# A change to a kernel

A Trainium2 kernel in raw Bass. Each change is traced through the code before it is run; then its result is given, and at the end why.

## The inputs

From the reference program:

~~~python
D_MODEL = 1024
BATCH = 1
SEQ = 256
DEPTH = 2
GRID_W = 64
CTX_LEN = 256
N_HEADS = 8
N_KV_HEADS = 2
HEAD_DIM = 64
GROUP = N_HEADS // N_KV_HEADS
ATTN_W = N_HEADS * HEAD_DIM
KV_W = N_KV_HEADS * HEAD_DIM
CONV_W = D_MODEL // 2
CONV_K = 3
WINDOW = 128
BLOCK = 128
D_FF = 2816
ROPE_THETA = 10000.0
EPS = 1e-6
N_MOD = 9
NEG_INF = -1e30
PROJ_SIZES = (ATTN_W, KV_W, KV_W, CONV_W, CONV_W, CONV_W, D_MODEL, D_MODEL)
PROJ_W = ATTN_W + 2 * KV_W + 3 * CONV_W + 2 * D_MODEL
kernel_name = 'hybrid_dit_gqa_sink_shortconv_macaron'
_drawn_inputs = setup_inputs
def setup_inputs(seed: int = 0) -> dict:
    key = jax.random.key(seed)
    ks = jax.random.split(key, 20)
    def nrm(k, shape, scale):
        return jax.random.normal(k, shape, jnp.float32) * scale
    return {
        'x': nrm(ks[0], (BATCH, SEQ, D_MODEL), 1.0),
        'c': nrm(ks[1], (BATCH, D_MODEL), 1.0),
        'ctx': nrm(ks[2], (BATCH, CTX_LEN, D_MODEL), 1.0),
        'c_ctx': nrm(ks[3], (D_MODEL,), 1.0),
        'w_ada': nrm(ks[4], (DEPTH, D_MODEL, N_MOD * D_MODEL), 0.5 * D_MODEL ** -0.5),
        'b_ada': nrm(ks[5], (DEPTH, N_MOD * D_MODEL), 0.02),
        'norm_w': 1.0 + nrm(ks[6], (DEPTH, 3, D_MODEL), 0.02),
        'ffn1_wi': nrm(ks[7], (DEPTH, D_MODEL, 2 * D_FF), D_MODEL ** -0.5),
        'ffn1_wo': nrm(ks[8], (DEPTH, D_FF, D_MODEL), D_FF ** -0.5),
        'w_in': nrm(ks[9], (DEPTH, D_MODEL, PROJ_W), D_MODEL ** -0.5),
        'conv_w': nrm(ks[10], (DEPTH, CONV_K, CONV_W), CONV_K ** -0.5),
        'sink': nrm(ks[11], (DEPTH, N_HEADS), 0.5),
        'w_oa': nrm(ks[12], (DEPTH, ATTN_W, D_MODEL), ATTN_W ** -0.5),
        'w_ob': nrm(ks[13], (DEPTH, CONV_W, D_MODEL), CONV_W ** -0.5),
        'w_out': nrm(ks[14], (DEPTH, D_MODEL, D_MODEL), D_MODEL ** -0.5),
        'ffn2_wi': nrm(ks[15], (DEPTH, D_MODEL, 2 * D_FF), D_MODEL ** -0.5),
        'ffn2_wo': nrm(ks[16], (DEPTH, D_FF, D_MODEL), D_FF ** -0.5),
        'final_norm_w': 1.0 + nrm(ks[17], (D_MODEL,), 0.02),
    }
def setup_inputs(seed=0):
    import zlib
    import numpy as np
    out = dict(_drawn_inputs(seed))
    spreads = {}
    factors = {'ctx': 3.357, 'norm_w': 4.582, 'sink': 8.0, 'final_norm_w': 2.88}
    for name, (base, spread) in spreads.items():
        noise = np.random.default_rng([zlib.crc32(name.encode()), seed]).standard_normal(out[name].shape)
        drawn = base * np.exp(spread * noise) if base else spread * noise
        out[name] = __import__('jax').numpy.asarray(drawn.astype(out[name].dtype))
    for name, factor in factors.items():
        out[name] = (out[name] * factor).astype(out[name].dtype)
    return out
~~~

## The kernel

This version passes the check below. Parts that the changes do not touch are left out, as marked.

~~~python
from contextlib import ExitStack
import numpy as np
import concourse.bass as bass
from concourse import mybir
P = 128
F32 = mybir.dt.float32
F32R = mybir.dt.float32r
ALU = mybir.AluOpType
ACT = mybir.ActivationFunctionType
AX_X = mybir.AxisListType.X
D = 1024
DC = D // P
SEQ = 256
CTX = 256
TOK = SEQ + CTX
DEPTH = 2
NMOD = 9
HEADS, KV_HEADS, HD = 8, 2, 64
# ... lines 19 to 23 left out
DFF = 2816
FC = DFF // P
GROUPS = FC // 2
# ... lines 27 to 36 left out
RING = 4
PIECE = 8 * P
V_NORM, V_CONV, V_FIN, V_C = 0, 48, 72, 80
V_BADA = 96
NVEC = V_BADA + DEPTH * NMOD * DC
def shape_constants():
# ... lines 43 to 54 left out
    return np.concatenate([np.cos(ang), np.sin(ang), rot, np.eye(P), np.full((P, P), 1.0 / D),
                           np.where(k <= q, 0.0, NEG), np.where(k >= q, 0.0, NEG)], axis=1).astype(np.float32)
N_CONST = 2 * SEQ + 5 * P
WI_P, WO_P, OA_P, OB_P, OUT_P = 4 * GROUPS, FC, CC, CC, DC
UNITS = ["kv", "q0", "q1", "c0", "u0", "b0", "c1", "u1", "b1"] + [f"g{i}" for i in range(8)]
PROJ_P = 2 * len(UNITS)
ACT_UNITS = [u for u, k in enumerate(UNITS) if k[0] in "qkcg"]
DVE_UNITS = [u for u, k in enumerate(UNITS) if k[0] in "ub"]
def piece_plan():
    first, n, ways = {}, 0, []
    for l in range(DEPTH):
        for name, count in (("wi1", WI_P), ("wo1", WO_P), ("proj", PROJ_P), ("oa", OA_P), ("ob", OB_P),
                            ("out", OUT_P), ("wi2", WI_P), ("wo2", WO_P)):
            first[name, l] = n
            ways += [4 if name == "proj" and 2 <= j < 6 else 2 if name == "oa" else 1 for j in range(count)]
            n += count
    at, loaded = [0] * RING, []
    for j, w in enumerate(ways):
        at[j % RING] += 16 * w
# ... lines 74 to 80 stand in the diff
    return (m + 4) % 8
def build(nc, x, c, ctx, c_ctx, w_ada, b_ada, norm_w, ffn1_wi, ffn1_wo, w_in, conv_w, sink, w_oa, w_ob, w_out,
          ffn2_wi, ffn2_wo, final_norm_w, consts, out):
    stack = ExitStack()
    with stack:
        def sb(name, shape, dt=F32):
            return stack.enter_context(nc.sbuf_tensor(name, shape, dt))
        def sem(name):
# ... lines 89 to 96 stand in the diff
        wL = sb("wL", [P, RING, PIECE], F32R)
        T = sb("T", [P, 4, TOK])
        cst = sb("cst", [P, N_CONST])
        VT = sb("VT", [P, NVEC])
        mod = sb("mod", [P, DEPTH * NMOD, DC, 2])
        normA = sb("normA", [P, 3 * DEPTH, DC, 2])
        gateH = sb("gateH", [P, 3 * DEPTH, DC, 2])
        cact = sb("cact", [P, 2, DC])
        sinkP = sb("sinkP", [P, DEPTH * HEADS])
        sinkN = sb("sinkN", [P, DEPTH * HEADS])
# ... lines 107 to 109 left out
        with ExitStack() as r:
            adaA = r.enter_context(nc.sbuf_tensor("adaA", [P, 2, D], F32))
            with ExitStack() as s:
                GH = s.enter_context(nc.sbuf_tensor("GH", [P, FC, TOK], F32R))
                GL = s.enter_context(nc.sbuf_tensor("GL", [P, FC, TOK], F32R))
            with ExitStack() as s:
                s.enter_context(nc.sbuf_tensor("hidden_front", [P, FC - 4, TOK], F32))
                rowS = s.enter_context(nc.sbuf_tensor("rowS", [P, TOK], F32))
                s.enter_context(nc.sbuf_tensor("hidden_mid", [P, 3 + FC - 4, TOK], F32))
                adaB = s.enter_context(nc.sbuf_tensor("adaB", [P, 2, D], F32))
            with ExitStack() as s:
                s.enter_context(nc.sbuf_tensor("before_squares", [P, 36, TOK], F32))
                sqT = s.enter_context(nc.sbuf_tensor("sqT", [P, 4, TOK], F32))
            with ExitStack() as s:
                def mb(name, shape, dt=F32):
                    return s.enter_context(nc.sbuf_tensor(name, shape, dt))
                QH = mb("QH", [P, 4, TOK], F32R)
                QL = mb("QL", [P, 4, TOK], F32R)
                KH = mb("KH", [P, TOK], F32R)
                KL = mb("KL", [P, TOK], F32R)
                V32 = mb("V32", [P, TOK])
                VH = mb("VH", [P, 4, P], F32R)
                VL = mb("VL", [P, 4, P], F32R)
                YH = mb("YH", [P, CC, TOK], F32R)
                YL = mb("YL", [P, CC, TOK], F32R)
                GA = mb("GA", [P, DC, TOK])
                PTH = mb("PTH", [P, 3, TOK], F32R)
                PTL = mb("PTL", [P, 3, TOK], F32R)
                with ExitStack() as s2:
                    GB = s2.enter_context(nc.sbuf_tensor("GB", [P, DC, TOK], F32))
                cC = mb("cC", [P, 2, TOK])
                cU = mb("cU", [P, 2, 2, SEQ + 2])
                cY = mb("cY", [P, 2, TOK])
                ropeT = mb("ropeT", [P, 2, SEQ])
            with ExitStack() as s:
                xin = s.enter_context(nc.sbuf_tensor("xin", [P, 4, D], F32))
                vin = s.enter_context(nc.sbuf_tensor("vin", [P, 3, P], F32))
                ada0a = s.enter_context(nc.sbuf_tensor("ada0a", [P, 4, D], F32))
                s.enter_context(nc.sbuf_tensor("around_rows", [P, 9, P], F32))
                ada0b = s.enter_context(nc.sbuf_tensor("ada0b", [P, 8, D], F32))
            with ExitStack() as s:
                yout = s.enter_context(nc.sbuf_tensor("yout", [P, 2, D], F32))
# ... lines 152 to 158 stand in the diff
        hi_done = sem("hi_done")
        lo_done = sem("lo_done")
        w_used = sem("w_used")
        in_vec, in_x, in_c, in_sink = sem("in_vec"), sem("in_x"), sem("in_c"), sem("in_sink")
        ada0_loaded = [sem(f"ada0_loaded{i}") for i in range(4)]
        ada_loaded = [sem(f"ada_loaded{i}") for i in range(4)]
        ada_used = sem("ada_used")
# ... lines 166 to 169 left out
        ada_out = sem("ada_out")
        vec_T, vec_out, c_silu = sem("vec_T"), sem("vec_out"), sem("c_silu")
        x_T = sem("x_T")
# ... lines 173 to 198 left out
        T_AFTER = [TOK, TOK, TOK, TOK, TOK, SEQ, SEQ]
        T_NORM = [TOK, TOK, TOK, TOK, TOK, SEQ, SEQ]
# ... lines 201 to 211 left out
        def wait_chunk(eng, l, name, m):
# ... lines 213 to 215 left out
            else:
                pieces = {"wo1": WO_P, "oa": OA_P, "ob": OB_P, "out": OUT_P, "wo2": WO_P}[name]
                eng.wait_ge(w_used, FIRST[name, l] + pieces)
        squares = [T[:, m] for m in range(4)] + [sqT[:, m] for m in range(4)]
        SUM_TILES = (0, 1, 2, 4, 6)
        block = stack.enter_context(nc.Block())
        @block.sync
        def _(sp):
            sp.dma_start(vin[0:48, 0, :], norm_w.rearrange("l j (k p) -> (l j k) p", p=P)).then_inc(in_vec, 16)
            sp.dma_start(vin[V_CONV:72, 0, :], conv_w.rearrange("l j (k p) -> (l j k) p", p=P)).then_inc(in_vec, 16)
            sp.dma_start(vin[V_FIN:80, 0, :], final_norm_w.rearrange("(k p) -> k p", p=P)).then_inc(in_vec, 16)
            sp.dma_start(vin[V_C:88, 0, :], c.rearrange("b (k p) -> (b k) p", p=P)).then_inc(in_vec, 16)
            sp.dma_start(vin[88:96, 0, :], c_ctx.rearrange("(k p) -> k p", p=P)).then_inc(in_vec, 16)
# ... lines 229 to 242 stand in the diff
                else:
                    sp.wait_ge(lo_done, i * 4 + (n0 + j - RING + 1))
            def load_columns(n0, j, src, kh, col, i=0):
                slot_free(n0, j, i)
                s = (n0 + j) % RING
                sp.dma_start(raw[:, s, :].rearrange("p (k n) -> p k n", k=4),
                             src.rearrange("(k p) n -> p k n", p=P)[:, 4 * kh:4 * kh + 4, bass.ds(col, 2 * P)]
                             ).then_inc(loaded[s], 16)
            def load_rows(n0, j, src, k, i=0):
                slot_free(n0, j, i)
                s = (n0 + j) % RING
# ... lines 254 to 265 stand in the diff
                        load_rows(n0, j, wo, i * RING + j, i)
                for j in range(FC // RING * RING, FC):
                    load_rows(n0, j, wo, j)
            for l in range(DEPTH):
                ffn_loads(l, "1", ffn1_wi[l], ffn1_wo[l])
                n0 = FIRST["proj", l]
                wv = w_in[l].rearrange("(k p) n -> p k n", p=P)
                for u, kind in enumerate(UNITS[:9]):
                    i = int(kind[1]) if kind != "kv" else 0
                    for kh in range(2):
                        if kind[0] == "q":
                            n = n0 + 2 * u + kh
                            slot_free(n, 0)
                            dst = raw[:, n % RING, :].rearrange("p (k b r d) -> p k b r d", k=4, b=2, r=2)
                            for b in range(2):
                                for r in range(2):
                                    col = Q0 + (2 * i + b + 4 * r) * HD
                                    sp.dma_start(dst[:, :, b, r, :], wv[:, 4 * kh:4 * kh + 4, col:col + HD]
                                                 ).then_inc(loaded[n % RING], 16)
                        else:
                            col = {"k": K0, "b": B0, "c": C0, "u": U0}[kind[0]] + 2 * P * i
                            load_columns(n0 + 2 * u + kh, 0, w_in[l], kh, col)
                with sp.Fori(0, 4) as i:
                    for j in range(4):
                        load_columns(n0 + 18, j, w_in[l], j % 2, i * (4 * P) + (j // 2) * 2 * P + GA0, i)
                for b in range(4):
                    n = FIRST["oa", l] + b
                    slot_free(n, 0)
                    for r in range(2):
                        sp.dma_start(raw[r * HD:(r + 1) * HD, n % RING, :],
                                     w_oa[l, (b + 4 * r) * HD:(b + 4 * r + 1) * HD, :]).then_inc(loaded[n % RING], 16)
# ... lines 297 to 301 left out
            for tb in range(2):
                sp.wait_ge(fin_out, 2 * tb + 2)
                sp.dma_start(out[0, tb * P:(tb + 1) * P, :], yout[:, tb, :]).then_inc(stored, 16)
            sp.wait_ge(stored, 32)
        @block.gpsimd
        def _(pool):
            def load_ada(mi, k, base, i=None):
                l, j = mi
                need = 4 * base + k // 2 - 1
                if i is None:
                    wait(pool, ada_used, need)
                    src = w_ada[l, k * P:(k + 1) * P, j * D:(j + 1) * D]
                else:
# ... lines 315 to 321 stand in the diff
                load_ada((0, 2), k, 2)
            with pool.Fori(1, 7) as i:
                for k in range(DC):
                    load_ada((0, 2), k, 2, i)
            pool.wait_ge(m_lo, 8)
            with pool.Fori(0, NMOD) as i:
# ... lines 328 to 330 left out
        def _(pe):
            mm = nc.tensor.matmul
            def triple(dst, wa, wb, ra, rb, start, stop, group_check=True):
                kw = {} if group_check else {"skip_group_check": True}
                mm(dst, wa, ra, start=start, stop=False, **kw)
# ... lines 336 to 344 stand in the diff
                if p == 0:
                    if i is None:
                        wait(pe, row_out, base)
# ... lines 348 to 354 stand in the diff
                                  start=(p == 0), stop=(p == 3), skip_group_check=True)
                last.then_inc(ada_used, 1)
            def ada_turn(base, i=None):
                pe.wait_ge(row_out, base + 1 if i is None else i + (base + 1))
                if i is None:
                    wait(pe, ada_out, base)
                else:
                    pe.wait_ge(ada_out, i + base)
                for q in range(4):
                    last = nc.tensor.transpose(ps[6][:, q * P:(q + 1) * P], rowS[:, q * P:(q + 1) * P], ident)
                last.then_inc(ada_T, 1)
            def columns_piece(n0, j, banks, kh, t, i=0, v=None):
                s = (n0 + j) % RING
                pe.wait_ge(lo_done, i * 4 + (n0 + j + 1))
                for k in range(4):
                    kk = 4 * kh + k
                    ws = [slice(k * 2 * P + b * P, k * 2 * P + (b + 1) * P) for b in range(2)]
                    if v is not None:
                        pe.wait_ge(h_hi, h_count(v, kk))
                        for b, w in enumerate(ws):
                            mm(ps[banks + b][:, 0:t], wH[:, s, w], hH[:, kk, 0:t], start=(kk == 0), stop=False,
                               skip_group_check=True)
                            mm(ps[banks + b][:, 0:t], wL[:, s, w], hH[:, kk, 0:t], start=False, stop=False,
                               skip_group_check=True)
                        pe.wait_ge(h_lo, h_count(v, kk))
                        for b, w in enumerate(ws):
                            last = mm(ps[banks + b][:, 0:t], wH[:, s, w], hL[:, kk, 0:t], start=False,
                                      stop=(kk == DC - 1), skip_group_check=True)
                        continue
                    for b, w in enumerate(ws):
                        last = triple(ps[banks + b][:, 0:t], wH[:, s, w], wL[:, s, w], hH[:, kk, 0:t], hL[:, kk, 0:t],
                                      kk == 0, kk == DC - 1, False)
                last.then_inc(w_used, 1)
            def rows_piece(n0, j, k, ra, rb, t, start, stop, i=0, bank_wait=None):
                s = (n0 + j) % RING
                pe.wait_ge(lo_done, i * 4 + (n0 + j + 1))
                for m in range(DC):
                    if bank_wait is not None:
                        bank_wait(m)
                    last = triple(ps[bank_of(m)][:, 0:t], wH[:, s, m * P:(m + 1) * P], wL[:, s, m * P:(m + 1) * P],
                                  ra[:, bass.ds(k, 1), 0:t].rearrange("p a t -> p (a t)") if not isinstance(k, int) else ra[:, k, 0:t],
                                  rb[:, bass.ds(k, 1), 0:t].rearrange("p a t -> p (a t)") if not isinstance(k, int) else rb[:, k, 0:t],
# ... lines 397 to 399 left out
                last.then_inc(w_used, 1)
            def mean_squares(v):
                t = T_NORM[v]
                wait(pe, x_ready, x_count(v, 0))
                for i, m in enumerate(SUM_TILES):
# ... lines 405 to 416 left out
            def norm_pe(v):
                mean_squares(v)
                spread_roots(v)
            def ffn(f, v):
                l, name = f // 2, "12"[f % 2]
# ... lines 422 to 456 stand in the diff
                    pe.wait_ge(ada_out, ada0 + count)
                def bank_wait(m):
                    if m == 4:
                        pe.wait_ge(a_out, 2 * GROUPS * (f + 1))
                    if m == 6:
                        pe.wait_ge(g_silu, 2 * GROUPS * (f + 1))
                pe.wait_ge(g_lo, 2 * GROUPS * (f + 1) - 2)
                for j in range(RING):
                    rows_piece(n0, j, j, GH, GL, t, j == 0, False, bank_wait=bank_wait if j == 0 else None)
                with pe.Fori(1, FC // RING) as i:
                    for j in range(RING):
                        rows_piece(n0, j, i * RING + j, GH, GL, t, False, False, i)
                pe.wait_ge(g_lo, 2 * GROUPS * (f + 1))
                for j in range(FC // RING * RING, FC):
# ... lines 471 to 484 left out
            def scores(l, s):
# ... lines 486 to 490 left out
                for j in range(tiles(l)):
                    if s > 0:
                        pe.wait_ge(pt_lo, tile_count(l, s - 1, j))
                    for q in range(2 if j == 2 else 1):
# ... lines 495 to 497 left out
                        dst = ps[4 + j][:, 0:TOK] if j < 2 else ps[6][:, q * CTX:(q + 1) * CTX]
                        last = triple(dst, QH[rows, b, qs], QL[rows, b, qs], KH[rows, keys], KL[rows, keys], True, True)
                    last.then_inc(s_mm, 1)
            def transpose_probs(l, s):
                for j in range(tiles(l)):
                    pe.wait_ge(p_norm, tile_count(l, s, j))
                    for q in range(4):
                        src = T[:, j, q * P:(q + 1) * P] if j < 2 else \
# ... lines 506 to 508 left out
            def weigh_values(l, s):
# ... lines 510 to 512 left out
                for kb in range(4):
                    ks = slice(kb * P, (kb + 1) * P)
                    last = triple(ps[7][:, 0:SEQ].rearrange("p (t q) -> p t q", t=2), VH[:, kb, :], VL[:, kb, :],
                                  PTH[:, 0:2, ks], PTL[:, 0:2, ks], kb == 0, kb == 3)
                if l == 0:
                    for kb in range(2):
                        ks = slice(kb * CTX, (kb + 1) * CTX)
# ... lines 520 to 574 left out
            for m in range(DC):
                if m >= 4:
                    pe.wait_ge(x_ready, m - 3)
                for tb in range(4):
                    last = nc.tensor.transpose(ps[m % 4][:, tb * P:(tb + 1) * P], xin[:, tb, m * P:(m + 1) * P], ident)
                last.then_inc(x_T, 1)
            mean_squares(0)
            spread_roots(0)
# ... lines 583 to 592 stand in the diff
                mixers(l)
                norm_pe(3 * l + 2)
                ffn(2 * l + 1, 3 * l + 2)
                norm_pe(3 * l + 3)
            for m in range(DC):
                pe.wait_ge(fin_ready, m + 1)
# ... lines 599 to 602 left out
        def _(act):
            av = nc.scalar.activation
            def hi(n0, j=0, i=0):
                s = (n0 + j) % RING
                if n0 + j >= PIECES and isinstance(i, int):
                    return
                if isinstance(i, int):
                    act.wait_ge(loaded[s], LOADED[n0 + j + 4 * i])
                    wait(act, w_used, n0 + j + 4 * i - RING + 1)
                else:
                    act.wait_ge(loaded[s], i * 16 + LOADED[n0 + j])
                    act.wait_ge(w_used, i * 4 + (n0 + j - RING + 1))
                av(wH[:, s, :], raw[:, s, :], ACT.Copy).then_inc(hi_done, 1)
            def roots_act(v):
# ... lines 617 to 622 left out
                av(root[:, 0, 0:nb], ps[4][:, 0:nb], ACT.Sqrt, bias=epsT[:, 0:1]).then_inc(rms, 1)
            def shift_act(v, n0):
                t = T_NORM[v]
                shift = 9 * (v // 3) + 3 * (v % 3)
                for m in range(DC):
                    for hf in range(halves(t)):
                        c0 = h_count(v, m) - halves(t) + hf + 1
                        cs = slice(hf * SEQ, (hf + 1) * SEQ)
                        act.wait_ge(hp_done, c0)
                        av(hH[:, m, cs], T[:, m % 2, cs], ACT.Identity, bias=mod[:, shift, m, hf:hf + 1]).then_inc(h_hi, 1)
# ... lines 633 to 636 left out
            def silu_evac(f, t, i):
                static = isinstance(i, int)
                for b in range(2):
                    act.wait_ge(w_used, i * RING + (FIRST["wi" + "12"[f % 2], f // 2] + 4))
                    wait(act, g_lo, i * 2 + 2 * GROUPS * f)
                    av(T[:, 2 + b, 0:t], ps[2 + b][:, 0:t], ACT.Silu).then_inc(g_silu, 1)
                for b in range(2):
                    act.wait_ge(g_prod, i * 2 + (2 * GROUPS * f + b + 1))
                    if static:
                        dst = GH[:, 2 * i + b, 0:t]
                    else:
                        dst = GH[:, bass.ds(i * 2 + b, 1), 0:t].rearrange("p a t -> p (a t)")
                    av(dst, T[:, 2 + b, 0:t], ACT.Copy).then_inc(g_hi, 1)
            def ffn_act(f, v):
                l, name = f // 2, "12"[f % 2]
                t = T_NORM[v]
                n0 = FIRST["wi" + name, l]
# ... lines 654 to 660 stand in the diff
                    hi(n0, 3, i)
                    silu_evac(f, t, i - 1)
                    hi(n0, 4, i)
                    hi(n0, 5, i)
                    value_evac(i)
# ... lines 666 to 668 left out
                group(1)
                with act.Fori(2, GROUPS - 1) as i:
                    group(i)
                i = GROUPS - 1
# ... lines 673 to 680 left out
                with act.Fori(0, FC // RING) as i:
                    for j in range(RING):
                        hi(n0, 2 + j, i)
                for j in range(FC // RING * RING, FC):
                    hi(n0 + 2 + j)
            def mixers_act(l):
                t = TOK if l == 0 else SEQ
                n0 = FIRST["proj", l]
                a0 = 26 * l
                def probs(s):
# ... lines 691 to 698 left out
                    av(stat[:, 3, 0:nq], stat[:, 1, 0:nq], ACT.Exp, bias=sinkP[:, h:h + 1]).then_inc(p_exp, 1)
# ... lines 700 to 707 left out
                def unit_evac(u):
                    kind = UNITS[u]
                    act.wait_ge(w_used, n0 + 2 * u + 2)
# ... lines 711 to 771 left out
            av(cact[:].rearrange("p v k -> p (v k)"), VT[:, V_C:V_C + 16], ACT.Silu).then_inc(c_silu, 1)
# ... lines 773 to 786 left out
        def _(dve):
            tt, ts, stt = nc.vector.tensor_tensor, nc.vector.tensor_scalar, nc.vector.scalar_tensor_tensor
            steps = [0]
            def mark(ins):
                steps[0] += 1
                ins.then_inc(vec_step, 1)
            def settle():
                dve.wait_ge(vec_step, steps[0])
            def lo(n0, j=0, i=0):
                s = (n0 + j) % RING
                if n0 + j >= PIECES and isinstance(i, int):
                    return
                dve.wait_ge(hi_done, n0 + j + 1 if isinstance(i, int) else i * 4 + (n0 + j + 1))
                tt(wL[:, s, :], raw[:, s, :], wH[:, s, :].bitcast(F32), ALU.subtract).then_inc(lo_done, 1)
            def rows_evac(base, i=None):
                dve.wait_ge(ada_used, 4 * (base + 1) if i is None else i * 4 + 4 * (base + 1))
                if i is not None or base > 0:
                    dve.wait_ge(ada_T, base if i is None else i + base)
                nc.vector.tensor_copy(rowS[:], ps[5][:]).then_inc(row_out, 1)
# ... lines 806 to 818 stand in the diff
            def roots_dve(v):
                t = T_NORM[v]
                for m in SUM_TILES[2:]:
                    dve.wait_ge(sq_done, DC * v + m + 2)
                    tt(squares[m][:, 0:t], squares[m][:, 0:t], squares[m + 1][:, 0:t], ALU.add).then_inc(sq_pair, 1)
                dve.wait_ge(rms, v + 1)
                nb = 2 * t // P
                mark(nc.vector.reciprocal(root[:, 1, 0:nb], root[:, 0, 0:nb]))
                settle()
# ... lines 828 to 838 stand in the diff
                t = T_NORM[6]
                dve.wait_ge(rms_row, 7)
                for m in range(DC):
                    if m >= 2:
                        dve.wait_ge(fin_T, 2 * (m - 1))
                    stt(T[:, m % 2, 0:t], X[:, m, 0:t], VT[:, V_FIN + m:V_FIN + m + 1], ps[4][:, 0:t],
                        ALU.mult, ALU.mult).then_inc(fin_ready, 1)
            def scale_dve(v, n0):
                t = T_NORM[v]
                mi = 9 * (v // 3) + 3 * (v % 3)
                dve.wait_ge(rms_row, v + 1)
                def scaled(m):
                    for hf in range(halves(t)):
                        cs = slice(hf * SEQ, (hf + 1) * SEQ)
                        stt(T[:, m % 2, cs], X[:, m, cs], normA[:, v, m, hf:hf + 1], ps[4][:, cs],
                            ALU.mult, ALU.mult).then_inc(hp_done, 1)
                def low(m):
                    for hf in range(halves(t)):
                        cs = slice(hf * SEQ, (hf + 1) * SEQ)
                        dve.wait_ge(h_hi, h_count(v, m) - halves(t) + hf + 1)
                        stt(hL[:, m, cs], T[:, m % 2, cs], mod[:, mi, m, hf:hf + 1], hH[:, m, cs].bitcast(F32),
# ... lines 860 to 870 stand in the diff
                        lo(n0 + 3)
            def residual(r):
                t = T_AFTER[r]
                l, q = (r - 1) // 3, (r - 1) % 3
                mi = 9 * l + 3 * q + 2
                dve.wait_ge(ada_out, mi + 1)
                mark(ts(gateH[:, r - 1], mod[:, mi], 0.5, None, ALU.mult))
                settle()
                for m in range(DC):
                    wait_chunk(dve, l, ("wo1", "out", "wo2")[q], m)
                    for hf in range(halves(t)):
                        cs = slice(hf * SEQ, (hf + 1) * SEQ)
                        stt(X[:, m, cs], ps[bank_of(m)][:, cs], gateH[:, r - 1, m, hf:hf + 1], X[:, m, cs],
                            ALU.mult, ALU.add).then_inc(x_ready, 1)
            def product(f, t, i):
                for b in range(2):
                    dve.wait_ge(g_silu, i * 2 + (2 * GROUPS * f + b + 1))
                    dve.wait_ge(a_out, i * 2 + (2 * GROUPS * f + b + 1))
                    tt(T[:, 2 + b, 0:t], T[:, 2 + b, 0:t], T[:, b, 0:t], ALU.mult).then_inc(g_prod, 1)
                for b in range(2):
                    dve.wait_ge(g_hi, i * 2 + (2 * GROUPS * f + b + 1))
                    if isinstance(i, int):
                        high, low = GH[:, 2 * i + b, 0:t], GL[:, 2 * i + b, 0:t]
                    else:
                        high = GH[:, bass.ds(i * 2 + b, 1), 0:t].rearrange("p a t -> p (a t)")
                        low = GL[:, bass.ds(i * 2 + b, 1), 0:t].rearrange("p a t -> p (a t)")
                    tt(low, T[:, 2 + b, 0:t], high.bitcast(F32), ALU.subtract).then_inc(g_lo, 1)
            def ffn_dve(f, v):
                l, name = f // 2, "12"[f % 2]
                t = T_NORM[v]
                n0 = FIRST["wi" + name, l]
                def group(i, ada0=None):
                    if ada0 is not None:
                        rows_evac(ada0 - 1, i)
                    lo(n0, 2, i)
                    lo(n0, 3, i)
                    product(f, t, i - 1)
                    if ada0 is not None:
                        ada_evac(ada0 - 1, i)
                    lo(n0, 4, i)
# ... lines 911 to 922 stand in the diff
                lo(n0 + 4 * i + 3)
                product(f, t, i - 1)
                lo(n0 + 4 * i + 4)
                lo(n0 + 4 * i + 5)
                product(f, t, i)
                n0 = FIRST["wo" + name, l]
                with dve.Fori(0, FC // RING) as i:
                    for j in range(RING):
                        lo(n0, 2 + j, i)
                for j in range(FC // RING * RING, FC):
                    lo(n0 + 2 + j)
            def rope_dve(l, bis):
                t = TOK if l == 0 else SEQ
                for bi in bis:
# ... lines 937 to 939 left out
                    mark(tt(ropeT[:, bi % 2, :], ps[4 + o % 2][:, 0:SEQ], sinT, ALU.mult))
                    mark(tt(w, w, cosT, ALU.mult))
# ... lines 942 to 949 left out
            def conv_taps(l, pair):
                segs = 2 if l == 0 else 1
                for k in range(CONV_K):
                    for b in range(2):
                        tap = VT[:, V_CONV + (l * CONV_K + k) * CC + 2 * pair + b:][:, 0:1]
                        src = cU[:, b, 0:segs, k:k + SEQ]
                        dst = cY[:, b, 0:segs * SEQ].rearrange("p (s t) -> p s t", s=segs)
# ... lines 957 to 966 left out
            def mixers_dve(l):
# ... lines 968 to 972 left out
                def unit_evac(u):
                    kind = UNITS[u]
                    dve.wait_ge(w_used, n0 + 2 * u + 2)
                    banks = [ps[2 * (u % 2) + b] for b in range(2)]
                    if kind[0] == "u":
                        dve.wait_ge(proj_act, 26 * l + 2 * ACT_UNITS.index(u - 1) + 2)
                        for b in range(2):
                            tt(cU[:, b, 0:segs, 1:SEQ + 1], banks[b][:, 0:t].rearrange("p (s t) -> p s t", s=segs),
                               cC[:, b, 0:t].rearrange("p (s t) -> p s t", s=segs), ALU.mult).then_inc(proj_dve, 1)
                        dve.wait_ge(proj_dve, 8 * l + 2 * DVE_UNITS.index(u) + 2)
                        conv_taps(l, int(kind[1]))
                    else:
                        for b in range(2):
                            w = cY[:, b, 0:t]
                            tt(w, banks[b][:, 0:t], w, ALU.mult).then_inc(proj_dve, 1)
                def maxima(s):
# ... lines 989 to 992 left out
                    for j in range(tiles(l)):
                        if j == 2:
                            dve.wait_ge(s_mm, tile_count(l, s, 2))
                            nq, src = 2, ps[6][:].rearrange("p (q k) -> p q k", q=2)
                        else:
                            if j == 0:
                                settle()
                            nq, src = 1, ps[4 + j][:]
# ... lines 1001 to 1058 left out
                for n in range(FIRST["ob", l] + 2, FIRST["ob", l] + 6):
                    lo(n)
                dve.wait_ge(oa_out, 8 * (l + 1))
                def branch_gate(m):
                    wait_chunk(dve, l, "ob", m)
                    stt(GB[:, m, 0:t], GB[:, m, 0:t], 1.0, ps[bank_of(m)][:, 0:t], ALU.add, ALU.mult
# ... lines 1065 to 1078 left out
                lo(FIRST["out", l] + 2)
                branch_sum(1)
                for m in range(1, DC):
                    if m + 1 < DC:
                        branch_sum(m + 1)
                    branch_low(m)
                    if m == 3:
                        lo(FIRST["out", l] + 3)
                for n in range(FIRST["out", l] + 4, FIRST["out", l] + DC + 2):
                    lo(n)
            nc.vector.memset(ps[5][:], 0.0).then_inc(bank5_zero, 1)
# ... lines 1090 to 1110 stand in the diff
                scale_vector(3 * l + 1)
                roots_dve(3 * l + 1)
                scale_dve(3 * l + 1, FIRST["proj", l])
                mixers_dve(l)
                residual(3 * l + 2)
# ... lines 1116 to 1118 left out
                scale_vector(3 * l + 2)
# ... lines 1120 to 1125 left out
            for tb in range(2):
                for half in range(2):
                    dve.wait_ge(fin_T, 2 * DC if half else DC - 1 + tb)
                    nc.vector.tensor_copy(yout[:, tb, half * TOK:(half + 1) * TOK], ps[2 * tb + half][:]
                                          ).then_inc(fin_out, 1)
_INS = ["x", "c", "ctx", "c_ctx", "w_ada", "b_ada", "norm_w", "ffn1_wi", "ffn1_wo", "w_in", "conv_w", "sink", "w_oa",
# ... lines 1132 to 1145 left out
~~~

## The check

Each version is built for the chip and then run in the instruction-level simulator with its race detector on. The run must end, and the outputs must be finite and agree with the reference within bounds. A version can fail by a data race, a semaphore race, a deadlock, NaN or inf, wrong values, a read of memory that it has not written, or a refusal by the build. The simulator fills memory that was never written with NaN and refuses most reads of bytes that still belong to an earlier tile.

## Change 1, to the kernel above

~~~diff
--- before.py
+++ after.py
@@ -74,7 +74,7 @@
         loaded.append(at[j % RING])
     return first, loaded, n
 FIRST, LOADED, PIECES = piece_plan()
-ADA_IN_FFN = {0: (2, 7), 1: (9, 9)}
+ADA_IN_FFN = {0: (2, 7, 1), 1: (9, 9, 0)}
 HEAD0 = 8
 STEP_HEAD = [b + 4 * r for b in range(4) for r in range(2)]
 def bank_of(m):
@@ -89,8 +89,6 @@
             return stack.enter_context(nc.semaphore(name))
         X = sb("X", [P, DC, TOK])
         hH = sb("hH", [P, DC, TOK], F32R)
-        with ExitStack() as s:
-            adaC = s.enter_context(nc.sbuf_tensor("adaC", [P, 4, D], F32))
         hL = sb("hL", [P, DC, TOK], F32R)
         raw = sb("raw", [P, RING, PIECE])
         wH = sb("wH", [P, RING, PIECE], F32R)
@@ -152,7 +150,7 @@
         ps = [stack.enter_context(nc.psum_tensor(f"ps{i}", [P, TOK], F32)) for i in range(8)]
         cosT, sinT = cst[:, 0:SEQ], cst[:, SEQ:2 * SEQ]
         o = 2 * SEQ
-        ada0 = [ada0a[:, k] for k in range(4)] + [ada0b[:, k] for k in range(8)] + [adaC[:, k] for k in range(4)]
+        ada0 = [ada0a[:, k] for k in range(4)] + [ada0b[:, k] for k in range(8)] + [xin[:, k] for k in range(4)]
         ada = [adaA[:, 0], adaA[:, 1], adaB[:, 0], adaB[:, 1]]
         rotM, ident, meanM, mask0, mask1 = (cst[:, o + j * P:o + (j + 1) * P] for j in range(5))
         loaded = [sem(f"loaded{i}") for i in range(RING)]
@@ -229,14 +227,18 @@
             for l in range(DEPTH):
                 sp.dma_start(vin[0:NMOD * DC, 1 + l, :],
                              b_ada[l].rearrange("(k p) -> k p", p=P)).then_inc(in_vec, 16)
+            sp.dma_start(sinkP[:], sink.rearrange("l h -> (l h)").partition_broadcast(P)).then_inc(in_sink, 16)
             sp.dma_start(cst[:], consts).then_inc(in_c, 16)
             sp.dma_start(xin[:, 0:2, :], x[0].rearrange("(t p) d -> p t d", p=P)).then_inc(in_x, 16)
             sp.dma_start(xin[:, 2:4, :], ctx[0].rearrange("(t p) d -> p t d", p=P)).then_inc(in_x, 16)
-            for i, dst in enumerate((ada0a[:], ada0b[:, 0:4], ada0b[:, 4:8], adaC[:])):
-                sp.dma_start(dst, w_ada[0].rearrange("(k p) n -> p k n", p=P)[:, 4 * (i % 2):4 * (i % 2) + 4,
-                                                                              (i // 2) * D:(i // 2 + 1) * D]
-                             ).then_inc(ada0_loaded[i], 16)
-            sp.dma_start(sinkP[:], sink.rearrange("l h -> (l h)").partition_broadcast(P)).then_inc(in_sink, 16)
+            def first_ada(h):
+                for kk, dst in enumerate((ada0a[:], ada0b[:, 0:4]) if h == 0 else (ada0b[:, 4:8], xin[:])):
+                    for j in range(2):
+                        sp.dma_start(dst[:, :, j * TOK:(j + 1) * TOK],
+                                     w_ada[0].rearrange("(k p) n -> p k n", p=P)[:, 4 * kk:4 * kk + 4,
+                                                                                 j * D + h * TOK:j * D + (h + 1) * TOK]
+                                     ).then_inc(ada0_loaded[2 * h + kk], 16)
+            first_ada(0)
             def slot_free(n0, j, i=0):
                 if isinstance(i, int):
                     wait(sp, lo_done, n0 + j + 4 * i - RING + 1)
@@ -254,12 +256,17 @@
                 sp.dma_start(raw[:, s, :], src[bass.ds(k * P, P), :]).then_inc(loaded[s], 16)
             def ffn_loads(l, name, wi, wo):
                 n0 = FIRST["wi" + name, l]
-                def group(i):
-                    for j in range(4):
-                        load_columns(n0, j, wi, j % 2, i * (2 * P) + (j // 2) * DFF, i)
-                group(0)
+                def group(i, half):
+                    for j in range(2 * half, 2 * half + 2):
+                        load_columns(n0, j, wi, half, i * (2 * P) + (j % 2) * DFF, i)
+                group(0, 0)
+                if n0 == 0:
+                    sp.wait_ge(x_T, DC)
+                    first_ada(1)
+                group(0, 1)
                 with sp.Fori(1, GROUPS) as i:
-                    group(i)
+                    group(i, 0)
+                    group(i, 1)
                 n0 = FIRST["wo" + name, l]
                 with sp.Fori(0, FC // RING) as i:
                     for j in range(RING):
@@ -315,7 +322,7 @@
                     pool.wait_ge(ada_used, i * 4 + need)
                     src = w_ada[l, k * P:(k + 1) * P, bass.ds(i * D + j * D, D)]
                 pool.dma_start(ada[k % 4], src).then_inc(ada_loaded[k % 4], 16)
-            pool.wait_ge(loaded[1], 16)
+            pool.wait_ge(ada_used, 8)
             for k in range(4):
                 pool.dma_start(ada[k], w_ada[0, k * P:(k + 1) * P, 2 * D:3 * D]).then_inc(ada_loaded[k], 16)
             for k in range(4, DC):
@@ -336,9 +343,10 @@
                 mm(dst, wa, rb, start=False, stop=False, **kw)
                 return mm(dst, wb, ra, start=False, stop=stop, **kw)
             def ada_pair(p, base, i=None):
+                first = i is None and base < 2
                 for k in (2 * p, 2 * p + 1):
-                    if base < 2:
-                        pe.wait_ge(ada0_loaded[2 * base + k // 4], 16)
+                    if first:
+                        pe.wait_ge(ada0_loaded[2 * base + k // 4], 32)
                         continue
                     count = 16 * (2 * (base - 2) + k // 4 + 1)
                     pe.wait_ge(ada_loaded[k % 4], count if i is None else i * 32 + count)
@@ -348,7 +356,7 @@
                     else:
                         pe.wait_ge(row_out, i + base)
                 for k in (2 * p, 2 * p + 1):
-                    src = ada0[8 * base + k] if base < 2 else ada[k % 4]
+                    src = ada0[8 * base + k] if first else ada[k % 4]
                     for h in range(2):
                         g = 2 * (k % 2) + h
                         last = mm(ps[5][32 * g:32 * g + 2, :], cact[:, :, k], src[:, h * TOK:(h + 1) * TOK],
@@ -422,35 +430,43 @@
                 t = T_NORM[v]
                 n0 = FIRST["wi" + name, l]
                 def group(i, ada_base=None, turn_base=None):
-                    if isinstance(i, int) and i == 0:
+                    static = isinstance(i, int)
+                    if static and i == 0:
                         wait(pe, x_ready, x_count(v, DC - 1))
                     else:
                         pe.wait_ge(a_out, i * 2 + 2 * GROUPS * f)
                     for j in range(4):
-                        if j == 2 and not (isinstance(i, int) and i == 0):
+                        if j == 1 and not (static and i == 0):
                             pe.wait_ge(g_silu, i * 2 + 2 * GROUPS * f)
-                        columns_piece(n0, j, 2 * (j // 2), j % 2, t, i,
-                                      v if isinstance(i, int) and i == 0 and j < 2 else None)
+                        columns_piece(n0, j, 2 * (j % 2), j // 2, t, i, v if static and i == 0 and j in (0, 2) else None)
                         if ada_base is not None:
-                            if isinstance(i, int):
+                            if static:
                                 ada_pair(j, ada_base + i)
                             else:
                                 ada_pair(j, ada_base, i)
                         if turn_base is not None and j == 0:
-                            if isinstance(i, int):
+                            if static:
                                 ada_turn(turn_base + i - 1)
                             else:
                                 ada_turn(turn_base - 1, i)
-                ada0, count = ADA_IN_FFN.get(f, (None, 0))
+                        if static and n0 == i == 0 and j < 2:
+                            ada_pair(2 * j, 1)
+                            ada_pair(2 * j + 1, 1)
+                            if j == 1:
+                                ada_turn(1)
+                ada0, count, g0 = ADA_IN_FFN.get(f, (None, 0, 0))
+                if g0:
+                    group(0)
                 if count:
                     pe.wait_ge(bank5_zero, f + 1)
-                group(0, ada0)
-                if count:
-                    with pe.Fori(1, count) as i:
-                        group(i, ada0, ada0)
-                    group(count, None, ada0)
-                if count + 1 < GROUPS:
-                    with pe.Fori(max(count, 0) + 1, GROUPS) as i:
+                    group(g0, ada0 - g0)
+                    with pe.Fori(g0 + 1, g0 + count) as i:
+                        group(i, ada0 - g0, ada0 - g0)
+                    group(g0 + count, None, ada0 - g0)
+                else:
+                    group(0)
+                if g0 + count + 1 < GROUPS:
+                    with pe.Fori(g0 + count + 1, GROUPS) as i:
                         group(i)
                 n0 = FIRST["wo" + name, l]
                 if count:
@@ -583,10 +599,9 @@
             pe.wait_ge(c_silu, 1)
             pe.wait_ge(bank5_zero, 1)
             pe.wait_ge(vec_out, 1)
-            for j in range(2):
-                for p in range(4):
-                    ada_pair(p, j)
-                ada_turn(j)
+            for p in range(4):
+                ada_pair(p, 0)
+            ada_turn(0)
             for l in range(DEPTH):
                 ffn(2 * l, 3 * l)
                 norm_pe(3 * l + 1)
@@ -654,7 +669,7 @@
                 n0w = n0
                 def value_evac(i):
                     for b in range(2):
-                        act.wait_ge(w_used, i * RING + (n0w + 2))
+                        act.wait_ge(w_used, i * RING + (n0w + 3))
                         av(T[:, b, 0:t], ps[b][:, 0:t], ACT.Copy).then_inc(a_out, 1)
                 def group(i):
                     hi(n0, 2, i)
@@ -806,13 +821,13 @@
             def ada_evac(base, i=None):
                 dve.wait_ge(ada_T, base + 1 if i is None else i + (base + 1))
                 if i is None:
-                    dst, bias = mod[:, base], VT[:, V_BADA + base * DC:V_BADA + (base + 1) * DC]
+                    dst = mod[:, 0:2, 4 * base:4 * base + 4]
+                    bias = VT[:, V_BADA:V_BADA + 2 * DC].rearrange("p (j k) -> p j k", j=2)[:, :, 4 * base:4 * base + 4]
                 else:
-                    dst = mod[:, bass.ds(i + base, 1)].rearrange("p a k v -> p (a k) v")
-                    bias = VT[:, bass.ds(i * DC + (V_BADA + base * DC), DC)]
-                dst = dst.rearrange("p (h q) v -> p h q v", h=2)
+                    dst = mod[:, bass.ds(i + base, 1)].rearrange("p a (h q) v -> p (a h) q v", h=2)
+                    bias = VT[:, bass.ds(i * DC + (V_BADA + base * DC), DC)].rearrange("p (h q) -> p h q", h=2)
                 part = ps[6][:].rearrange("p (q e h r) -> p h q e r", q=4, e=2, h=2)
-                bias = bias.rearrange("p (h q) -> p h q", h=2).unsqueeze(3).broadcast_to([P, 2, 4, 2])
+                bias = bias.unsqueeze(3).broadcast_to([P, 2, 4, 2])
                 tt(dst, part[:, :, :, 0, 0:2], bias, ALU.add).then_inc(ada_part, 1)
                 dve.wait_ge(ada_part, base + 1 if i is None else i + (base + 1))
                 tt(dst, part[:, :, :, 1, 0:2], dst, ALU.add).then_inc(ada_out, 1)
@@ -828,11 +843,13 @@
                 for tb in range(t // P):
                     ts(T[:, 2, tb * P:(tb + 1) * P], ident, root[:, 1, 2 * tb:2 * tb + 1], float(D),
                        ALU.mult, ALU.mult).then_inc(rms_diag, 1)
-            def scale_vector(v):
+            def scale_vector(v, need=None, ks=slice(0, DC)):
                 mi = 9 * (v // 3) + 3 * (v % 3)
-                dve.wait_ge(ada_out, mi + 2)
-                mark(stt(normA[:, v], mod[:, mi + 1], 1.0,
-                         VT[:, V_NORM + v * DC:V_NORM + (v + 1) * DC].unsqueeze(2).broadcast_to([P, DC, 2]),
+                dve.wait_ge(ada_out, mi + 2 if need is None else need)
+                nk = ks.stop - ks.start
+                mark(stt(normA[:, v, ks], mod[:, mi + 1, ks], 1.0,
+                         VT[:, V_NORM + v * DC + ks.start:V_NORM + v * DC + ks.stop].unsqueeze(2
+                                                                                 ).broadcast_to([P, nk, 2]),
                          ALU.add, ALU.mult))
                 settle()
             def final_scale():
@@ -860,11 +877,19 @@
                             ALU.add, ALU.subtract).then_inc(h_lo, 1)
                 scaled(0)
                 for m in range(DC):
+                    if v == 0 and m == 1:
+                        lo(1)
+                    if v == 0 and m == 3:
+                        low(m)
+                        rows_evac(1)
+                        ada_evac(1)
+                        scale_vector(0, 2, slice(4, DC))
                     if m + 1 < DC:
                         if m >= 1:
                             dve.wait_ge(h_lo, h_count(v, m - 1))
                         scaled(m + 1)
-                    low(m)
+                    if v > 0 or m != 3:
+                        low(m)
                     if m == 3:
                         lo(n0 + 2)
                     if m == 6:
@@ -911,12 +936,14 @@
                     lo(n0, 5, i)
                 lo(n0, 4)
                 lo(n0, 5)
-                ada0, count = ADA_IN_FFN.get(f, (None, 0))
+                ada0, count, g0 = ADA_IN_FFN.get(f, (None, 0, 0))
+                if g0:
+                    group(1)
                 if count:
-                    with dve.Fori(1, count + 1) as i:
-                        group(i, ada0)
-                if count + 1 < GROUPS - 1:
-                    with dve.Fori(count + 1, GROUPS - 1) as i:
+                    with dve.Fori(g0 + 1, g0 + count + 1) as i:
+                        group(i, ada0 - g0)
+                if g0 + count + 1 < GROUPS - 1:
+                    with dve.Fori(g0 + count + 1, GROUPS - 1) as i:
                         group(i)
                 i = GROUPS - 1
                 lo(n0 + 4 * i + 2)
@@ -1090,21 +1117,20 @@
             dve.wait_ge(vec_T, 1)
             nc.vector.tensor_copy(VT[:], ps[6][:, 0:NVEC]).then_inc(vec_out, 1)
             mark(nc.vector.memset(epsT[:], EPS))
-            dve.wait_ge(in_sink, 16)
-            mark(ts(sinkN[:], sinkP[:], -1.0, None, ALU.mult))
             for m in range(DC):
                 dve.wait_ge(x_T, m + 1)
                 nc.vector.tensor_copy(X[:, m, :], ps[m % 4][:]).then_inc(x_ready, 1)
             roots_dve(0)
+            dve.wait_ge(in_sink, 16)
+            mark(ts(sinkN[:], sinkP[:], -1.0, None, ALU.mult))
             dve.wait_ge(vec_out, 1)
             rows_evac(0)
             ada_evac(0)
-            rows_evac(1)
-            ada_evac(1)
+            scale_vector(0, 1, slice(0, 4))
             lo(0)
-            lo(1)
             for l in range(DEPTH):
-                scale_vector(3 * l)
+                if l > 0:
+                    scale_vector(3 * l)
                 scale_dve(3 * l, FIRST["wi1", l])
                 ffn_dve(2 * l, 3 * l)
                 residual(3 * l + 1)
~~~

### Trace

1. Hunks in order.
- `ADA_IN_FFN` gains a third field `g0`: 1 for f=0, 0 for f=1.
- `adaC` (a buffer over hL) goes; `ada0[12:16]` becomes `xin`.
- SP: sinkP load moves earlier; `first_ada(h)` fills ada0a/ada0b/xin by column half, two DMAs per `ada0_loaded` semaphore; FFN column pieces are reordered; SP waits for x_T.
- Pool waits for `ada_used` 8 instead of `loaded[1]`.
- PE: `first`, count 32, new piece order, base 1 moved into group 0 (ps5, ps6), shifted loops.
- ACT: `value_evac` waits for n0w+3.
- DVE: `ada_evac` addressing, partial `scale_vector`, lo(1) and evacuation 1 inside `scale_dve`, shifted `ffn_dve` loops, sinkN moved.

2. Column halves. For h, each dst is [P,4,1024]; `dst[:, :, j*TOK:(j+1)*TOK]` receives columns `j*D + h*TOK`, width 512. PE reads `src[:, h*TOK:...]` with its h equal to j. Base 0 uses ada0 0..7 (ada0a, ada0b 0:4), base 1 uses 8..15 (ada0b 4:8, xin), which are the destinations of first_ada(0) and (1). Two DMAs of 16 and a wait for 32: the full count, so both have landed, as the Trainium skill's DMA page requires.
The evacuation view has h = j and q = four 128-column blocks, so `mod[:, 0:2, 4*base:4*base+4]` is [P,2,4,2] and matches `part[:, :, :, 0, 0:2]`. The bias has the same [j, k] split before broadcast. Values agree.

3. Does xin get overwritten while still read? SP executes `sp.wait_ge(x_T, DC)` before `first_ada(1)`; x_T is on the last transpose of each m, and MATMULs complete in program order. Closed. x, ctx, cst and vin loads are issued before that wait, and the transposes depend only on those and x_ready, so SP cannot hang there.

4. Overlaps, bytes after adaA: xin 0–16384, vin to 17920, ada0a to 34304, around_rows to 38912, ada0b to 71680. rowS is 36864–38912, inside around_rows. sqT is 73728–81920, adaB 81920–90112. GH is 0–45056, GL 45056–90112.
Group 0's GH tiles 0,1 cover xin bytes 0–4096. `silu_evac` waits for `w_used` 4, after piece 3. Base-1 pairs follow pieces 0 and 1 on PE, so they are complete. GL tiles 0,1 (45056–49152) hit ada0b 0:4, read even earlier.
Does the one-group shift collide with the tail? The last pairs are now in group 7 and the last turn in group 8. GH tile 18 (rowS) and GL tile 18 (adaB) belong to group 9, whose silu waits for all four group-9 pieces. Closed.

5. Piece order. Load: `load_columns(n0, j, wi, half, ... (j % 2) * DFF)` for j in 0,1 then 2,3. PE: bank `2*(j % 2)`, kh `j // 2`. Both give j=0 value/kh0, 1 gate/kh0, 2 value/kh1, 3 gate/kh1. Value banks finish at piece 2, matching n0w+3; gate banks at piece 3, matching +4. Gate banks are first written at j=1, where the g_silu wait now sits. h is waited for in j=0 (k 0–3) and j=2 (k 4–7), covering j=1 and 3. Value_evac(0) writes T[:,0:2]; piece 2 has waited for h_lo of k=7, so `low` has finished with T.

6. Could the early evacuation deadlock? DVE at m=1 runs lo(1), needing hi_done 2; lo(1) used to stand before `scale_dve`, so ACT could reach hi(1) without it, and SP issues pieces 0 and 1 before waiting. At m=3, low(3) runs first, so h_lo for k 0–3 is complete. PE piece 0 needs lo_done 1 and those; pairs 0,1 need row_out 1 (from `rows_evac(0)`) and ada0_loaded[2]; piece 1 needs lo_done 2; pairs 2,3 bring ada_used to 8. `rows_evac(1)` waits for 8 and ada_T 1, giving row_out 2; `ada_turn(1)` waits for row_out 2 and ada_out 1, giving ada_T 2; `ada_evac(1)` waits for 2. Then `scale_vector(0, 2, slice(4, DC))` and scaled(4). PE piece 2 needs lo(2), which follows scaled(4). No cycle.

7. Does ACT read mod chunk 4..7 too early? Its shift for m waits for `hp_done`, which for m≥4 rises only after `scale_vector` waited for ada_out 2 and settled. For m≤3 only ada_out 1 data is used, ordered by scaled(0)'s predecessors. In scaled(4), T[:,0] is free because h_lo of m=2 is waited for. Closed.

8. Shifted loops, f=0. PE group(0), then group(1, 1): ada_pair(j, 2), `first` false, count 16 for k<4, 32 for k≥4. Fori(2,8): base 1, i=2: count 16*(-2+0+1) = -16, so 64-16 = 48, the third load; i=7: 208 and 224, the last loads (7 mods × 32). A negative constant beside a register also occurs in `i * 4 + (n0 + j - RING + 1)` at n0=0, j=2, which is -1, so this is no new form. Turn at i=2: base 0, row_out ≥ 3, ada_out ≥ 2. Group 8: ada_turn(8), row_out ≥ 9.
DVE: group(1) plain, Fori(2,9): rows_evac(0,i): i=2 needs ada_used 12, i=8 needs 36. ada_evac(0,i) writes mod i, 2..8. Fori(9,10), then static 10. PE tail is Fori(9,11). The wait `ada0 + count` is 9, met.
f=1: PE 0, 1..8, turn 17 in group 9, then 10; DVE 1..9. f=2,3: count 0 gives 0 and Fori(1,11), DVE 1..9. All consistent.

9. Group-loop deadlock, i=2: DVE first waits for PE group 1. That needs lo through 7, done in DVE group(1), and g_silu 2 from silu_evac(0), which precedes product's reply. PE group 2 piece 0 needs lo(8), done in DVE group(1); its turn needs row_out 3, given at the head of DVE group 2, whose ada_evac follows. At PE j=1, g_silu comes from ACT after hi(2), hi(3), which need their loads and w_used 4i. No cycle.

10. Pool: `ada_used` 8, then loads of mod 2 into adaA/adaB; k=4 needs 9, given by group 1's first pair. PE's group 1 waits for those loads; the order is acyclic. ps5 and ps6 reuse is guarded by row_out and ada_out.

11. sinkN's mark now follows `roots_dve(0)`. Whether ACT's roots wait on an absolute `vec_step` value is in left-out lines; epsT's mark keeps its place ahead of the moved one. `settle` uses the running count. sinkN's in_sink wait moved with it.

12. Weighing: nothing printed fails. The riskiest access is the DMA into xin as second-half weights: writes are held by `sp.wait_ge(x_T, DC)`, PE reads by the 32 count, and GH's overwrite by w_used 4. The remaining doubt is in left-out ACT lines. A pass is expected.

Verdict before the run: it passes the check (chance of passing: 85 in 100).

### Result

The version failed with a data race.

~~~text
RaceCondition: Single-core race (core 0)
READ(raw) without proper synchronization with prior op WRITE(raw) that updates loaded2 to 32, but this READ only waited on loaded2 >= 16. The prior op is SDMA packets on HWDGE queue of SP (qSPDynamicHW) engines 0,1,2,3,4,5,6,7,8,9,10,11,12,13,14,15 (#25 on engine 0).
Prior Instruction I-106 :  SP DMACopy out=[dt.float32@raw_set+2048:[[4096, 128], [256, 4], [1, 256]], R64[SP_bcreg0_lo:SP_bcreg0_hi]] in=[dt.float32@in_ffn1_wi_set:R[SP_tmp_104][[5632, 128], [720896, 4], [1, 256]], R64[SP_bcreg0_lo:SP_bcreg0_hi]] queue=qSPDynamicHW mode=Copy oob_is_err=True cce_op=AluOpType.bypass single_packet=False ant_dge_precooked=True  update:S[loaded2]+=16
Current Instruction I-9291 : DVE TensorTensor wait:S[hi_done]>=3 out=[dt.float32r@wL_set+2048:[[4096, 128], [1, 1024]]] in=[dt.float32@raw_set+2048:[[4096, 128], [1, 1024]], dt.float32@wH_set+2048:[[4096, 128], [1, 1024]]] op=AluOpType.subtract  update:S[lo_done]++1
~~~

## Trying a fix

I-9291, the read, is a DVE `lo` on raw slot 2 waiting for `hi_done` 3; I-106, the prior write, is SP's looped load raising `loaded2` to 32, hence piece 6. Piece 2's `lo` comes before `lo_done` 3, which releases that load, so the read is piece 6's own. Change 1 adds a plain `group(1)` in `ffn_dve`. It calls `lo(n0, 2, 1)`, whose integer branch waits for `n0 + j + 1` = 3 and drops the group; 7 is needed. Previously `group` ran only inside `Fori`, where `i * 4` is counted. A count of 3 brings only `loaded2` 16. Pieces 7, 8 and 9 have the same slip. The wait must count four pieces per group for integers too; mending `lo` covers these four and keeps `group(1)`, while `hi` already adds `4 * i`.

~~~diff
--- before.py
+++ after.py
@@ -812,5 +812,5 @@
                 if n0 + j >= PIECES and isinstance(i, int):
                     return
-                dve.wait_ge(hi_done, n0 + j + 1 if isinstance(i, int) else i * 4 + (n0 + j + 1))
+                dve.wait_ge(hi_done, i * 4 + (n0 + j + 1))
                 tt(wL[:, s, :], raw[:, s, :], wH[:, s, :].bitcast(F32), ALU.subtract).then_inc(lo_done, 1)
             def rows_evac(base, i=None):
~~~

`group(1)` now waits for `hi_done` 7, 8, 9 and 10, each raised after ACT waited for that piece's load, so `raw` and `wH` are both ready. Calls with i = 0 keep their counts. No cycle appears: `hi` of piece 6 needs only `lo_done` 3 through SP and `w_used` 3. The residual risk is a later fault, in the shifted loops with base 0 or in left-out ACT lines; the traced counts there agree, so a pass is likely. Chance of passing: 86 in 100.

The patched version passed the check.

The run confirms that the new wait removes the reported race, and no other fault showed; the patched version was not run on a chip. The patch cures the fault: each wait now names its own piece, nothing of the change is lost, and calls with i = 0 are unaltered. The guard `if n0 + j >= PIECES and isinstance(i, int):` in `lo` and `hi` also omits `4 * i`, harmless at this call.

## Why change 1 failed

The rule comes from the code and the Trainium skill's DMA page: only the full increment means the data has landed, so a reader must wait for a count that its own load precedes. Before the change, `group` took only register values and the static tail put the offset into the piece number, `lo(n0 + 4 * i + 2)`. A chip could read stale `raw` or `wH`, overwrite `wL` before PE finishes, and raise `lo_done` early.

The trace in hindsight. Step 9's "That needs lo through 7, done in DVE group(1)" holds as an argument about deadlock, but it counted only the pieces that `group(1)` handles and never checked that `lo` waits for them; step 8 likewise passed over the call with "group(1) plain". Neither substituted i=1 into the integer branch of `lo`.

The printed `slot_free` shows the contrast, since its integer branch carries `4 * i`. Step 8's "All consistent" was false: it covered a helper whose integer branch was never evaluated at 1. Step 12 ranked the xin reload as riskiest, while the peeled DVE group was the riskier new access. Its "nothing printed fails" was false as well, since `lo` and the new `group(1)` call are both printed; the fault did not lie in the left-out ACT lines.

To carry over. When a loop trip is peeled so that a helper receives a nonzero Python integer where it only ever had a register or zero, evaluate that integer branch of every helper it calls and compare the wait with the register form.
